# A change to a kernel

A Trainium2 kernel in raw Bass. Each change is traced through the code before it is run; then its result is given, and at the end why.

## The inputs

From the reference program:

~~~python
D_MODEL = 1024
BATCH = 1
SEQ = 2048
DEPTH = 1
DEC_BATCH = 8
DEC_SEQ = 16
PAST_LEN = 256
CHUNK = 64
LEFT_CHUNKS = 8
LEFT_CONTEXT = LEFT_CHUNKS * CHUNK
MIX_WIDTH = D_MODEL
HEAD_DIM = 64
ATT_WIDTH = MIX_WIDTH // 2
RWKV_WIDTH = MIX_WIDTH - ATT_WIDTH
ATT_HEADS = ATT_WIDTH // HEAD_DIM
RWKV_HEADS = RWKV_WIDTH // HEAD_DIM
MAX_REL_DIST = 128
DECAY_LORA = 64
ICLR_LORA = 64
RMS_EPS = 1e-6
GN_EPS = 64e-5
ATT_COLS = 4 * ATT_WIDTH
RWKV_SHIFT_COLS = 3 * RWKV_WIDTH + DECAY_LORA + ICLR_LORA
IN_COLS = ATT_COLS + RWKV_SHIFT_COLS + RWKV_WIDTH
kernel_name = 'hymba_chunkattn_rwkv7_stream_step'
F32 = jnp.float32
_drawn_inputs = setup_inputs
def setup_inputs(seed: int = 0) -> dict:
    key = jax.random.key(seed)
    ks = jax.random.split(key, 24)
    n = lambda i, shape: jax.random.normal(ks[i], shape, F32)
    win = min(LEFT_CONTEXT, PAST_LEN)
    return {
        'x_prompt': n(0, (BATCH, SEQ, D_MODEL)),
        'x_sample': n(1, (DEC_BATCH, DEC_SEQ, D_MODEL)),
        'cache_attn_k': n(2, (DEPTH, DEC_BATCH, ATT_HEADS, win, HEAD_DIM)),
        'cache_attn_v': n(3, (DEPTH, DEC_BATCH, ATT_HEADS, win, HEAD_DIM)),
        'state_rwkv_wkv': 0.1 * n(4, (DEPTH, DEC_BATCH, RWKV_HEADS, HEAD_DIM, HEAD_DIM)),
        'state_rwkv_shift': n(5, (DEPTH, DEC_BATCH, 1, RWKV_SHIFT_COLS)),
        'norm_gain': 1.0 + 0.05 * n(6, (DEPTH, D_MODEL)),
        'w_in': n(7, (DEPTH, D_MODEL, IN_COLS)) * D_MODEL ** -0.5,
        'q_norm_gain': 1.0 + 0.05 * n(8, (DEPTH, HEAD_DIM)),
        'k_norm_gain': 1.0 + 0.05 * n(9, (DEPTH, HEAD_DIM)),
        'rel_pos_bias': 0.1 * n(10, (DEPTH, ATT_HEADS, 2 * MAX_REL_DIST + 1)),
        'shift_mix': jax.random.uniform(ks[11], (DEPTH, RWKV_SHIFT_COLS), F32),
        'decay_base': jax.random.uniform(ks[12], (DEPTH, RWKV_WIDTH), F32, -6.0, -1.0),
        'decay_lora_up': 0.1 * n(13, (DEPTH, DECAY_LORA, RWKV_WIDTH)),
        'iclr_base': 0.1 * n(14, (DEPTH, RWKV_WIDTH)),
        'iclr_lora_up': n(15, (DEPTH, ICLR_LORA, RWKV_WIDTH)) * ICLR_LORA ** -0.5,
        'key_remove_scale': 0.85 + 0.05 * n(16, (DEPTH, RWKV_WIDTH)),
        'key_iclr_scale': 1.0 + 0.05 * n(17, (DEPTH, RWKV_WIDTH)),
        'bonus_scale': 0.1 * n(18, (DEPTH, RWKV_HEADS, HEAD_DIM)),
        'out_norm_gain': 1.0 + 0.05 * n(19, (DEPTH, RWKV_WIDTH)),
        'out_norm_bias': 0.01 * n(20, (DEPTH, RWKV_WIDTH)),
        'w_out': n(21, (DEPTH, MIX_WIDTH, D_MODEL)) * MIX_WIDTH ** -0.5,
    }
def setup_inputs(seed=0):
    import zlib
    import numpy as np
    out = dict(_drawn_inputs(seed))
    spreads = {}
    factors = {'q_norm_gain': 8.0, 'rel_pos_bias': 8.0, 'out_norm_gain': 3.085, 'out_norm_bias': 23.124}
    for name, (base, spread) in spreads.items():
        noise = np.random.default_rng([zlib.crc32(name.encode()), seed]).standard_normal(out[name].shape)
        drawn = base * np.exp(spread * noise) if base else spread * noise
        out[name] = __import__('jax').numpy.asarray(drawn.astype(out[name].dtype))
    for name, factor in factors.items():
        out[name] = (out[name] * factor).astype(out[name].dtype)
    return out
~~~

## The kernel

This version passes the check below. Parts that the changes do not touch are left out, as marked.

~~~python
import math
from contextlib import ExitStack
import concourse.bass as bass
from concourse import mybir
F32 = mybir.dt.float32
F32R = mybir.dt.float32r
ACT = mybir.ActivationFunctionType
ALU = mybir.AluOpType
AX_X = mybir.AxisListType.X
P = 128
D = 1024
KT = D // P
# ... lines 13 to 25 left out
CH = 64
# ... lines 27 to 71 left out
class Shared:
    def __init__(self, nc, ctx):
# ... lines 74 to 76 left out
        def sem(name):
            return ctx.enter_context(nc.semaphore("n_" + name))
# ... lines 79 to 81 left out
        self.consts_loaded = sem("consts_loaded")
# ... lines 83 to 108 left out
GAIN_AT, QK_GAIN_AT, FAR_AT, K_GAIN_AT, ATT_CONST_W = 0, KT, KT + 2, KT + 2 + H, KT + 2 + H + HD
def attention_phase(nc, io, shared):
    with ExitStack() as ctx:
# ... lines 112 to 114 left out
        def sem(name):
            held.append(ctx.enter_context(nc.semaphore("a_" + name)))
            return held[-1]
# ... lines 118 to 157 left out
        consts_loaded, bias_loaded, bias_less, bias_ready = sem("consts_loaded"), sem("bias_loaded"), sem("bias_less"), sem("bias_ready")
# ... lines 159 to 185 left out
        def _(sp):
# ... lines 187 to 225 left out
            sp.dma_start(consts[:], io["att_consts"]).then_inc(consts_loaded, 16)
# ... lines 227 to 273 left out
        def _(pool):
# ... lines 275 to 279 left out
            def split_lo(n):
                pool.wait_ge(x_hi_ready, n + 1)
                wait(pool, proj_ready, 3 * (n - 1))
                nc.gpsimd.tensor_tensor(x_lo[n % 2][:], xT[n % 3][:], x_hi[n % 2][:].bitcast(F32), ALU.subtract).then_inc(x_lo_ready, 1)
# ... lines 284 to 300 left out
            pool.wait_ge(consts_loaded, 16)
            pool.wait_ge(bias_loaded, 32)
            far = consts[:, FAR_AT:FAR_AT + H].rearrange("p (h o) -> p h o", o=1).broadcast_to([P, H, P])
            nc.gpsimd.tensor_tensor(old_bias[:, :, FAR:OLD], old_bias[:, :, FAR:OLD], far, ALU.subtract).then_inc(bias_less, 1)
            nc.gpsimd.tensor_tensor(new_bias[:], new_bias[:], far, ALU.subtract).then_inc(bias_less, 1)
            pool.wait_ge(bias_less, 2)
            nc.gpsimd.memset(old_bias[CH:P, :, 0:CH], MASKED).then_inc(bias_ready, 1)
            nc.gpsimd.memset(new_bias[0:CH, :, P - CH:P], MASKED).then_inc(bias_ready, 1)
# ... lines 309 to 322 left out
        def _(act):
            act.preload_act_table_set(ACT_TABLES)
            def norm_stats(n):
                act.wait_ge(x_loaded, 16 * (n + 1))
                wait(act, x_logms, n)
                nc.scalar.activation(x_tok[:], x_tok[:], ACT.Square, accum_out=sumsq).then_inc(x_sumsq, 1)
# ... lines 329 to 331 left out
                nc.scalar.activation(logms, sumsq, ACT.Ln, scale=1.0 / D, bias=eps).then_inc(x_logms, 1)
                act.wait_ge(x_logms, n + 1)
                nc.scalar.activation(rstd[:, n:n + 1], logms, ACT.Exp, scale=-0.5).then_inc(x_rstd, 1)
# ... lines 335 to 338 left out
            def split_w(k):
                act.wait_ge(w_loaded[k % RAWS], 16 * (k // RAWS + 1))
                nc.scalar.activation(w_hi[:, k, :], w_raw[k % RAWS], ACT.Copy, scale=gainT[:, k:k + 1]).then_inc(w_hi_ready, 1)
            def product(n, g):
                return ps_s[:, g * 512:(g + 1) * 512] if n == 0 else ps_proj[:]
            def read_qk(n, g):
# ... lines 345 to 349 left out
                nc.scalar.activation(qk[:, g, :], product(n, g), ACT.Copy, scale=rstd[:, n:n + 1]).then_inc(proj_read, 1)
            def read_v(n):
# ... lines 352 to 354 left out
                nc.scalar.activation(v[:, n % RING, :], product(n, 2), ACT.Copy, scale=rstd[:, n:n + 1]).then_inc(proj_read, 1)
            def square_qk(n, g):
                act.wait_ge(proj_read, 3 * n + g + 1)
                wait(act, qk_summed, 2 * n + g)
                nc.scalar.activation(qk_sq_out[:], qk[:, g, :], ACT.Square).then_inc(qk_sq, 1)
            def qk_stats(n, g):
                act.wait_ge(qk_summed, 2 * n + g + 1)
                wait(act, qk_scaled, 2 * n + g - 1)
                nc.scalar.activation(qk_rstd[:, g * H:(g + 1) * H], qk_ss[:, g * H:(g + 1) * H], ACT.Ln, scale=1.0 / HD, bias=eps).then_inc(qk_logms, 1)
                act.wait_ge(qk_logms, 2 * n + g + 1)
                nc.scalar.activation(qk_rstd[:, g * H:(g + 1) * H], qk_rstd[:, g * H:(g + 1) * H], ACT.Exp, scale=-0.5).then_inc(qk_rstd_ready, 1)
            def read_qT(n):
                act.wait_ge(qk_turned, 2 * n + 1)
                wait(act, scored, NP * (n - 1))
                nc.scalar.activation(qT[n % 2][:], ps_turn[:].rearrange("p (c n) -> p c n", c=NP), ACT.Copy,
                                     scale=consts[:, QK_GAIN_AT:QK_GAIN_AT + 1]).then_inc(qkT_ready, 1)
            def read_kT(n):
                act.wait_ge(qk_turned, 2 * n + 2)
                wait(act, scored, NP * (n - 1))
                nc.scalar.activation(kT[:, :, n % RING, :], ps_turn[:].rearrange("p (c n) -> p c n", c=NP), ACT.Copy,
                                     scale=consts[:, QK_GAIN_AT + 1:QK_GAIN_AT + 2]).then_inc(qkT_ready, 1)
            def exps(t, c):
# ... lines 377 to 380 left out
                for e in range(2):
                    nc.scalar.activation(probs[s % 2][:, e, lo * P:WIN], probs[s % 2][:, e, lo * P:WIN], ACT.Exp,
                                         bias=neg_max[s % 2][:, e:e + 1],
# ... lines 384 to 404 left out
            act.wait_ge(consts_loaded, 16)
# ... lines 406 to 461 left out
        def _(dve):
            def split_lo():
                dve.wait_ge(x_hi_ready, 1)
                nc.vector.tensor_tensor(x_lo[0][:], xT[0][:], x_hi[0][:].bitcast(F32), ALU.subtract).then_inc(x_lo_ready, 1)
            def split_w(k):
                dve.wait_ge(w_hi_ready, k + 1)
                nc.vector.scalar_tensor_tensor(out=w_lo[:, k, :], in0=w_raw[k % RAWS], scalar=gainT[:, k:k + 1], in1=w_hi[:, k, :].bitcast(F32),
                                               op0=ALU.mult, op1=ALU.subtract).then_inc(w_lo_ready, 1)
            def sum_qk(n, g):
                dve.wait_ge(qk_sq, 2 * n + g + 1)
                wait(dve, qk_rstd_ready, 2 * n + g - 1)
                nc.vector.tensor_reduce(qk_ss[:, g * H:(g + 1) * H], qk_sq_out[:].rearrange("p (h d) -> p h d", h=H), AX_X,
                                        ALU.add).then_inc(qk_summed, 1)
# ... lines 475 to 479 left out
            def bias_and_max(t, c):
# ... lines 481 to 484 left out
                nc.vector.scalar_tensor_tensor(out=out[:, :, OLD:WIN], in0=ps_new, scalar=SCALE, in1=new_bias[:, 2 * c:2 * c + 2, :],
                                               op0=ALU.mult, op1=ALU.add).then_inc(new_biased, 1)
                if lo * P < OLD:
                    nc.vector.scalar_tensor_tensor(out=out[:, :, lo * P:OLD], in0=ps_old[:, :, lo * P:OLD], scalar=SCALE,
                                                   in1=old_bias[:, 2 * c:2 * c + 2, lo * P:OLD], op0=ALU.mult,
                                                   op1=ALU.add).then_inc(old_biased, 1)
# ... lines 491 to 504 left out
            def split_shift_w():
                dve.wait_ge(shared.shift_w_hi, 1)
                nc.vector.tensor_tensor(shared.shift_w_first[1][:, 0], shared.raw[0][:], shared.shift_w_first[0][:, 0].bitcast(F32),
                                        ALU.subtract).then_inc(shared.shift_w_lo, 1)
            def split_shift_x(k):
                dve.wait_ge(shared.shift_x_hi, k + 1)
                nc.vector.tensor_tensor(shared.shift_x_first[1][:, k], shared.shift_x[:, :, k, :], shared.shift_x_first[0][:, k].bitcast(F32),
                                        ALU.subtract).then_inc(shared.shift_x_lo, 1)
            nc.vector.memset(eps, EPS).then_inc(eps_ready, 1)
            split_lo()
            dve.wait_ge(consts_loaded, 16)
# ... lines 516 to 698 left out
def rwkv_projection_phase(nc, io, shared):
    with ExitStack() as ctx:
# ... lines 701 to 703 left out
        def sem(name):
            held.append(ctx.enter_context(nc.semaphore("j_" + name)))
            return held[-1]
# ... lines 707 to 774 left out
        def _(sp):
# ... lines 776 to 818 left out
            for g in range(GROUPS + 1):
                for q, m, c, a, j, i in units(g):
# ... lines 821 to 834 left out
                    if g == GROUPS and c == 4:
# ... lines 836 to 846 left out
                        sp.dma_start(r_consts[:], io["shape_consts"]).then_inc(shared.consts_loaded, 16)
# ... lines 848 to 861 left out
        def _(pool):
# ... lines 863 to 865 left out
            nc.gpsimd.tensor_scalar(rest[:], shift_in[:, :, 0], -1.0, 1.0, ALU.mult, ALU.add).then_inc(rest_ready, 1)
            pool.wait_ge(mix_loaded, 32)
            for q, (g, c, a) in enumerate(SHIFT_UNITS):
# ... lines 869 to 873 left out
                nc.gpsimd.tensor_tensor(v_prev[:], v_prev[:], v_raw[t % 2], ALU.subtract).then_inc(v_less, 1)
# ... lines 875 to 878 left out
                nc.gpsimd.tensor_tensor(v_raw[t % 2], v_prev[:], v_raw[t % 2], ALU.add).then_inc(v_mixed, 1)
# ... lines 880 to 958 left out
        def _(dve):
            def split_w(b):
                dve.wait_ge(w_hi_ready, b + 1)
                nc.vector.tensor_tensor(w_lo[W_ORDER[b]], w_raw[b % 2][:], w_hi[W_ORDER[b]].bitcast(F32), ALU.subtract).then_inc(w_lo_ready, 1)
            def split_x(g, k):
                n, hi = tiles_of(g), x_hi[g % 2]
                dve.wait_ge(x_hi_ready, KT * g + k + 1)
                nc.vector.tensor_tensor(x_lo[g % 2][:, k, 0:n, :], xT[:, 0:n, k, :], hi[:, k, 0:n, :].bitcast(F32),
                                        ALU.subtract).then_inc(x_lo_ready, 1)
            def split_gate_w(i):
                dve.wait_ge(shared.gate_w_hi, i + 1)
                nc.vector.tensor_tensor(gate_lo[:, 0, 2 * i:2 * i + 2, :], w_raw[0][:].rearrange("p k n -> p (k n)").rearrange("p (k n) -> p k n", k=2),
                                        gate_hi[:, 0, 2 * i:2 * i + 2, :].bitcast(F32), ALU.subtract).then_inc(shared.gate_w_lo, 1)
            def split_gate_x():
                dve.wait_ge(shared.gate_x_hi, 2)
                nc.vector.tensor_tensor(gate_x_lo[:], w_raw[1][:], gate_x_hi[:].bitcast(F32), ALU.subtract).then_inc(shared.gate_x_lo, 2)
# ... lines 975 to 979 left out
            for g in range(GROUPS + 1):
                for q, m, c, a, j, i in units(g):
# ... lines 982 to 984 left out
                    if c is not None:
# ... lines 986 to 988 left out
                        last = nc.vector.scalar_tensor_tensor(out=out[j][:, 0:n], in0=ps[j][:, 0:n], scalar=rest[:, b:b + 1],
                                                              in1=part[j][:, 0:n], op0=ALU.mult, op1=ALU.add)
                        if g == GROUPS:
                            last = nc.vector.scalar_tensor_tensor(out=by_stream(out[j][:, n:], SL), in0=by_stream(ps[j][:, n:], SL), scalar=rest[:, b:b + 1],
                                                                  in1=by_stream(part[j][:, 1 + n:], SL + 1)[:, :, 0:SL], op0=ALU.mult, op1=ALU.add)
# ... lines 994 to 1032 left out
def rwkv_phase(nc, io, shared):
    with ExitStack() as ctx:
# ... lines 1035 to 1037 left out
        def sem(name):
            held.append(ctx.enter_context(nc.semaphore("r_" + name)))
            return held[-1]
# ... lines 1041 to 1048 left out
        LN_UP = 65536.0
        NCH = P // CH
# ... lines 1051 to 1053 left out
            return shared.place("r_" + name, shape, word, dt)
        consts, params = shared.consts, shared.params
        kiclr_rest = sb("kiclr_rest", [P, PAIRS])
        xs = shared.xs
# ... lines 1058 to 1064 stand in the diff
        late = sb("late", [P, 4 * NCH * PAIRS * 2 * CH])
        LATE = NCH * PAIRS * 2 * CH
        def second(i, part=0, parts=1):
            size = LATE // parts
            return late[:, i * LATE + part * size:i * LATE + (part + 1) * size]
        ar = [sb("ar", [P, PAIRS, NCH, 2, CH])[:], second(0).rearrange("p (c n k l) -> p c n k l", c=PAIRS, n=NCH, k=2)]
        g_last = sb2("g_last", [P, PAIRS, NS])
        v_tok, v_swap, k_swap, b_tok = (sb2(n, [P, UNITS, HD]) for n in ("v_tok", "v_swap", "k_swap", "b_tok"))
        km, bm = ([sb(n, [P, UNITS, 2, CH])[:], second(i).rearrange("p (m k l) -> p m k l", m=UNITS, k=2)]
                  for i, n in ((1, "km"), (2, "bm")))
        bonus = sb2("bonus", [P, UNITS])
        z_mat, y_mat = ([sb(n, [P, UNITS, CH])[:], second(3, i, 2).rearrange("p (m l) -> p m l", m=UNITS)]
                        for i, n in enumerate(("z_mat", "y_mat")))
        w_mat = w_temp[:].rearrange("p (m l) -> p m l", m=UNITS)
        z_cross, y_cross = at("z_cross", [P, PAIRS, CH], AT_XS1 + XS_TILES * P + PW + P)[:], at("y_cross", [P, PAIRS, CH], AT_SPARE - PAIRS * CH)[:]
# ... lines 1080 to 1092 left out
        gn_eps, ln_back = small[:, 32:33], small[:, 33:34]
        OF_AR = PAIRS * 2 * NB * CH
# ... lines 1095 to 1103 left out
        def const(name, mode=None):
            at, n = CONST_AT[name if mode is None else f"{name}_{mode}"]
            return consts[:, at:at + n]
        ident = const("ident")
# ... lines 1108 to 1115 left out
        def level_cols(n, c):
            return slice(n * 512 + c * CH, n * 512 + (c + 1) * CH)
# ... lines 1118 to 1141 left out
        def chunk(n):
            return slice(n * CH, (n + 1) * CH)
        def units_of(n):
            return slice(n * PAIRS, (n + 1) * PAIRS)
        def cols_of(n):
            return slice(n * PAIRS * HD, (n + 1) * PAIRS * HD)
        params_loaded, xs_loaded, states_loaded = shared.params_loaded, shared.xs_loaded, sem("states_loaded")
# ... lines 1149 to 1155 stand in the diff
            "tanh", "acc", "g_run", "inv_g", "g_last", "kk", "kk_sq", "kk_hi", "kk_lo", "kk_log", "rnorm", "kk_n",
            "ahat", "rhat", "fac", "kmod", "bmul", "bt", "kt", "rkr", "a_eye", "z2", "y2", "z2_crossed",
            "y_sum", "y_centred", "y_sq", "y_var", "y_log", "y_rstd", "y_scaled", "y_gained", "y_based",
# ... lines 1159 to 1170 left out
        JOB_ORDER = ((("bonus", -1), ("decay", 0), ("k_tok", -1), ("B0", -1), ("B1", -1)),
                     (("iclr", 0), ("b_tok", -1), ("K0", -1), ("K1", -1), ("kk_sum", 0)))
# ... lines 1173 to 1200 left out
        def was_written(eng, t, name):
            wait(eng, job_written[name], t)
        def was_read(eng, t, name):
            eng.wait_ge(job_read[name], t + 1)
        def need(eng, t, *names):
            for n in names:
                eng.wait_ge(ready[n], t + 1)
# ... lines 1208 to 1217 stand in the diff
        def out_bank(j):
            return ps_job[0] if j else ps_gate
        gate_blocks = [(j, slice(k, k + 2)) for j in range(2) for k in range(0, KT, 2)]
# ... lines 1221 to 1251 left out
        def runs(ap, mode):
            n, size = (NCH, CH) if mode == "p" else (NS, SL)
# ... lines 1254 to 1265 left out
        def _(sp):
# ... lines 1267 to 1303 left out
            def gates(t, u, mode):
# ... lines 1305 to 1315 left out
                for j in range(2):
                    if t == DEC and j == 1:
                        yield 16
                        need(sp, DEC, "bt", "kt", "rkr")
                        load_go(1, go_loaded[1], go_loaded[1])
                        was_written(sp, DEC + 1, "bonus")
# ... lines 1322 to 1327 left out
                        for name in ("B0", "K0", "B1", "K1", "k_tok", "b_tok"):
                            was_written(sp, DEC + 1, name)
# ... lines 1330 to 1352 left out
            def mix(t, u, mode):
# ... lines 1354 to 1356 left out
                was_written(sp, t - 1, "iclr")
# ... lines 1358 to 1370 left out
            def tail(t, u, mode):
                yield 20.5 if mode == "p" else 45.5 - LAST_TAIL
                need(sp, t, "out")
                for n in range(NCH):
                    rows = io["o_rwkv"][t * P + n * CH:t * P + (n + 1) * CH, :].rearrange("l (c g d) -> g l c d", g=2, d=HD)
# ... lines 1376 to 1393 left out
        def _(pool):
            nc.gpsimd.memset(g_run[:], 1.0).then_inc(set_up, 1)
            nc.gpsimd.memset(state[:], 0.0).then_inc(set_up, 1)
            nc.gpsimd.memset(gn_eps, GN_EPS).then_inc(set_up, 1)
            nc.gpsimd.memset(ln_back, 8 * 0.6931471805599453).then_inc(set_up, 1)
            pool.wait_ge(params_loaded, 16)
            nc.gpsimd.tensor_scalar(kiclr_rest[:], param("key_iclr_scale"), -1.0, 1.0, ALU.mult, ALU.add).then_inc(set_up, 1)
            pool.wait_ge(set_up, 5)
            consts_loaded = shared.consts_loaded
            def mix(t, u, mode):
                yield 13
# ... lines 1405 to 1410 stand in the diff
                nc.gpsimd.tensor_tensor(kk_sq[:], kk[:], kk[:], ALU.mult).then_inc(ready["kk_sq"], 1)
            def front(t, u, mode):
                yield 0
                need(pool, t, "fac")
                past(pool, t, "kt", "rkr")
                nc.gpsimd.tensor_tensor(c4(kmod[:]), xs[u][:, 4:8], c4(fac[:]), ALU.mult).then_inc(ready["kmod"], 1)
                yield 2
                was_written(pool, t, "bonus")
# ... lines 1419 to 1422 left out
                need(pool, t, "kk_n")
                past(pool, t, "bt")
                nc.gpsimd.tensor_tensor(bmul[:], kk_n[:], a_gate[:], ALU.mult).then_inc(ready["bmul"], 1)
                yield 30.3
                pool.wait_ge(consts_loaded, 16)
                was_read(pool, t, "B0")
                was_read(pool, t, "B1")
                nc.gpsimd.tensor_tensor(bm[u][:, :, 0, :], bm[u][:, :, 0, :], repeated(const("eye"), UNITS), ALU.add).then_inc(ready["a_eye"], 1)
            def back(t, u, mode):
                if mode == "s":
                    streams = const("stream_of").rearrange("p (o b q) -> p o b q", o=1, q=1).broadcast_to([P, PAIRS, NB, HD])
                    def of_streams(x, n):
                        return x[:, units_of(n), :].rearrange("p m (o d) -> p m o d", o=1).broadcast_to([P, PAIRS, NB, HD])
                    for n in range(NCH):
# ... lines 1437 to 1441 left out
                        if n == 1:
                            yield 30
                            was_read(pool, t, "bonus")
# ... lines 1445 to 1448 left out
                            nc.gpsimd.tensor_tensor(halves, halves, base, ALU.add).then_inc(ready["y_based"], 1)
# ... lines 1450 to 1452 left out
            def tail(t, u, mode):
# ... lines 1454 to 1456 left out
                was_read(pool, t, "bonus")
# ... lines 1458 to 1472 left out
                nc.gpsimd.tensor_tensor(halves, halves, base, ALU.add).then_inc(ready["y_based"], 1)
                yield 18.3
                need(pool, t, "y_based", "v_bonus")
                nc.gpsimd.tensor_tensor(y_tok[:], y_tok[:], y_sq[:], ALU.add).then_inc(ready["out"], 1)
            def split_x(t):
                wait(pool, gate_written, 2 * t)
                for i in range(2):
                    ks = slice(4 * i, 4 * i + 4)
                    pool.wait_ge(x_hi_ready, 2 * t + i + 1)
                    nc.gpsimd.tensor_tensor(x_lo[:, ks, :], x_raw[t % 2][:, ks, :], x_hi[:, ks, :].bitcast(F32), ALU.subtract).then_inc(x_lo_ready, 1)
            def split_out_w(k):
                pool.wait_ge(shared.out_w_hi, k + 1)
                nc.gpsimd.tensor_tensor(out_lo[:, k, :], out_raw[OUT_RAW[k]][:].rearrange("p k n -> p (k n)"), out_hi[:, k, :].bitcast(F32),
                                        ALU.subtract).then_inc(shared.out_w_lo, 1)
# ... lines 1487 to 1496 left out
                for k in range(4, 6):
                    split_out_w(k)
            tiles(pool, front, back, mix, tail, gates, out=out)
# ... lines 1500 to 1505 stand in the diff
                    act.preload_act_table_set("sigmoid_and_others")
# ... lines 1507 to 1512 stand in the diff
                for c in range(PAIRS):
                    last = nc.scalar.activation(sig[:, pair_cols(c)], ps[:, pair_cols(c)], ACT.Sigmoid, bias=param("decay_base")[:, c:c + 1])
                last.then_inc(read, 1)
                yield 18.2
                ps, read = written(act, t, "iclr")
                past(act, t, "fac", "bmul")
# ... lines 1519 to 1529 stand in the diff
                for c in range(PAIRS):
                    last = nc.scalar.activation(fac[:, pair_cols(c)], a_gate[:, pair_cols(c)], ACT.Identity, bias=kiclr_rest[:, c:c + 1],
                                                scale=param("key_iclr_scale")[:, c:c + 1])
                last.then_inc(ready["fac"], 1)
# ... lines 1534 to 1539 stand in the diff
                    act.wait_ge(dec_copied, 1)
# ... lines 1541 to 1551 stand in the diff
                if t == 0:
                    for j in range(2):
                        act.wait_ge(shared.xs_stored[j], 16 * XS_STORES[j])
                for name, buf in (("k_tok", k_swap), ("b_tok", b_tok)):
# ... lines 1556 to 1589 left out
            def tail(t, u, mode):
# ... lines 1591 to 1593 left out
                nc.scalar.activation(y_sq[:], y_tok[:], ACT.Square).then_inc(ready["y_sq"], 1)
                yield 8.3
                need(act, t, "y_var")
                nc.scalar.activation(y_rstd, y_var, ACT.Ln, scale=1.0 / HD, bias=gn_eps).then_inc(ready["y_log"], 1)
                need(act, t, "y_log")
                nc.scalar.activation(y_rstd, y_rstd, ACT.Exp, scale=-0.5).then_inc(ready["y_rstd"], 1)
# ... lines 1600 to 1605 left out
            def copy_gates(t, j):
                if t == 0 and j == 0:
                    act.wait_ge(shared.shift_stored, 48)
                act.wait_ge(gate_written, 2 * t + 1 + j)
                wait(act, gate_stored[j], 16 * t)
                nc.scalar.activation(gate_out[j][:], ps_gate[:], ACT.Copy).then_inc(gate_copied, 1)
# ... lines 1612 to 1622 left out
            def gates(t, u, mode):
                yield 11.3
                copy_gates(t, 0)
# ... lines 1626 to 1634 left out
                        open_gates(n, go_loaded[n], z_opened)
                    for k in range(2, 5):
                        yield (0, 0, 24.5, 28, 31.5)[k]
                        split_w(k)
# ... lines 1639 to 1652 stand in the diff
            def out(t, u, mode):
                def round_z(n, i):
                    act.wait_ge(z_turned, 2 * n + i + 1)
                    nc.scalar.activation(z_hi[n][:, 4 * i:4 * i + 4, :].rearrange("p k n -> p (k n)"), ps_job[i][:], ACT.Copy).then_inc(z_hi_ready, 1)
# ... lines 1657 to 1679 left out
                    act.wait_ge(y_added, 2 + j + 1)
                    act.dma_start(rows_of(io["y_prompt"], D)[P:2 * P, OUT_X[j]], gate_out[j][:]).then_inc(y_stored[j], 16)
            tiles(act, front, back, mix, tail, gates, first_gates, out)
# ... lines 1683 to 1695 stand in the diff
                nc.vector.tensor_tensor_scan(acc[:], const("run", mode), sig[:], 0.0, ALU.mult, ALU.add).then_inc(ready["acc"], 1)
                yield 23
# ... lines 1698 to 1706 stand in the diff
                g = g[:, :, :, 0:size] if shifted else g[:, :, :, 1:]
                if mode == "p":
                    return nc.vector.tensor_tensor(ar[u][:, :, :, kind, :], by_run(x, mode), g, ALU.mult)
# ... lines 1710 to 1713 left out
            def front(t, u, mode):
# ... lines 1715 to 1718 left out
                if t > 0:
                    yield 1.3
                    bound_norm(t)
                yield 6.3
                need(dve, t, "rnorm", "kk")
                nc.vector.scalar_tensor_tensor(out=kk_n[:], in0=kk[:], scalar=-1.0, in1=kk_n[:], op0=ALU.mult,
                                               op1=ALU.mult).then_inc(ready["kk_n"], 1)
                need(dve, t, "kk_n", "g_run")
                wait(dve, ready["ps_y"], t - 1)
                scaled(u, 0, c4(kk_n[:]), True, mode).then_inc(ready["ahat"], 1)
# ... lines 1729 to 1733 left out
                was_written(dve, t, "B1")
                nc.vector.scalar_tensor_tensor(out=bt[:], in0=bmul[:], scalar=-1.0, in1=inv_g[:], op0=ALU.mult,
                                               op1=ALU.mult).then_inc(ready["bt"], 1)
                yield 17.7
                need(dve, t, "kmod")
                was_written(dve, t, "K1")
                nc.vector.tensor_tensor(kt[:], kmod[:], inv_g[:], ALU.mult).then_inc(ready["kt"], 1)
# ... lines 1741 to 1743 left out
                nc.vector.tensor_copy(g_last[u][:, :, 0:k], runs(g_run, mode)[:, :, :, CH if mode == "p" else SL]).then_inc(ready["g_last"], 1)
                wait(dve, ready["ps_y"], t - 1)
                for name, out, n in (("B0", bm, 0), ("K0", km, 0), ("B1", bm, 1), ("K1", km, 1)):
                    yield GRAM_AT[n] + 1.2
                    ps, read = written(dve, t, name)
                    nc.vector.tensor_tensor(out[u][:, units_of(n)].rearrange("p c k l -> p c (k l)"), c4(ps[:]),
                                            repeated(const("gram", mode), PAIRS), ALU.mult).then_inc(read, 1)
                    if name == "K1":
# ... lines 1752 to 1754 left out
                        nc.vector.tensor_tensor(z_mat[u][:], bm[u][:, :, 0, :], repeated(const("pairs"), UNITS), ALU.mult).then_inc(ready["z2"], 1)
# ... lines 1756 to 1762 left out
            def back(t, u, mode):
                L = LEVELS[mode]
                for l in range(L):
                    level = repeated(const("levels")[:, l * CH:(l + 1) * CH], UNITS)
# ... lines 1767 to 1778 left out
                if mode == "p":
                    for n in range(NCH):
# ... lines 1781 to 1783 left out
                        nc.vector.tensor_tensor(state[:], state[:], ps_s[:, cols_of(n)].rearrange("p (c d) -> p c d", c=PAIRS),
                                                ALU.add).then_inc(s_added, 1)
                        if n == 0:
                            decay_state(t, u, n)
                else:
# ... lines 1789 to 1791 left out
                    stream_cols = const("stream_cols").rearrange("p (o b l) -> p o b l", o=1, b=NB).broadcast_to([P, 2, NB, CH])
                    for n in range(NCH):
# ... lines 1794 to 1796 left out
                        for c in range(PAIRS):
                            src = ar[u][:, c, n].rearrange("p k (o l) -> p k o l", o=1).broadcast_to([P, 2, NB, CH])
                            nc.vector.tensor_tensor(ar_of[:, c], src, stream_cols, ALU.mult).then_inc(ar_masked, 1)
                if mode == "s":
                    need(dve, t, "g_last")
                    dve.wait_ge(states_loaded, 16)
                    for n in range(NCH):
# ... lines 1804 to 1806 left out
                        for i, ps in enumerate((ps_s[:], ps_streams)):
                            x = states[:, 2 * i:2 * i + 2, now, :].rearrange("p c b d -> p c (b d)")
                            last = nc.vector.tensor_tensor(x, x, ps.rearrange("p (c w) -> p c w", c=2), ALU.add)
# ... lines 1810 to 1813 left out
            def tail(t, u, mode):
# ... lines 1815 to 1817 left out
                nc.vector.tensor_reduce(y_sum, heads(ps_y[:]), AX_X, ALU.add).then_inc(ready["y_sum"], 1)
                need(dve, t, "y_sum")
                wait(dve, o_stored, 64 * t)
                nc.vector.scalar_tensor_tensor(out=heads(y_tok[:]), in0=spread(y_sum, HD), scalar=-1.0 / HD, in1=heads(ps_y[:]),
                                               op0=ALU.mult, op1=ALU.add).then_inc(ready["y_centred"], 1)
# ... lines 1823 to 1831 left out
                nc.vector.tensor_reduce(y_var, heads(y_sq[:]), AX_X, ALU.add).then_inc(ready["y_var"], 1)
# ... lines 1833 to 1835 left out
                if mode == "s":
                    yield 8.8
                    need(dve, t, "y_rstd", "y_gained", "y_sq")
                    nc.vector.tensor_tensor(heads(y_tok[:]), rhs[:], spread(y_rstd, HD), ALU.mult).then_inc(ready["y_scaled"], 1)
                    need(dve, t, "y_scaled")
# ... lines 1841 to 1847 stand in the diff
                    nc.vector.tensor_tensor(w_lo[:, j, ks, :], gate_block(x_raw[i % 2][:]), w_hi[:, j, ks, :].bitcast(F32),
                                            ALU.subtract).then_inc(w_lo_ready, 1)
                if t == 1:
                    yield 31.6
                    dve.wait_ge(x_hi_ready, 4)
                    dve.wait_ge(gate_written, 2)
                    nc.vector.tensor_tensor(x_lo[:], x_raw[1][:], x_hi[:].bitcast(F32), ALU.subtract).then_inc(x_lo_ready, 2)
# ... lines 1855 to 1862 left out
            def add_x(n, j):
                dve.wait_ge(y_summed, 2 * n + j + 1)
                dve.wait_ge(x_half_loaded[j], 16 * (n + 1))
                nc.vector.tensor_tensor(gate_out[j][:], gate_out[j][:], out_bank(j)[:], ALU.add).then_inc(y_added, 1)
            def out(t, u, mode):
                def split_w(k):
                    dve.wait_ge(shared.out_w_hi, k + 1)
                    nc.vector.tensor_tensor(out_lo[:, k, :], out_raw[OUT_RAW[k]][:].rearrange("p k n -> p (k n)"), out_hi[:, k, :].bitcast(F32),
                                            ALU.subtract).then_inc(shared.out_w_lo, 1)
                def split_z(n, i):
                    dve.wait_ge(z_hi_ready, 2 * n + i + 1)
                    nc.vector.tensor_tensor(z_lo[n][:, 4 * i:4 * i + 4, :].rearrange("p k n -> p (k n)"), ps_job[i][:],
                                            z_hi[n][:, 4 * i:4 * i + 4, :].rearrange("p k n -> p (k n)").bitcast(F32), ALU.subtract).then_inc(z_lo_ready, 1)
# ... lines 1876 to 1893 left out
                for i in range(2):
                    yield 32 + 2 * i
                    dve.wait_ge(shared.z_first_hi, i + 1)
                    nc.vector.tensor_tensor(x_lo[:, 4 * i:4 * i + 4, :].rearrange("p k n -> p (k n)"), ps_job[1][:],
                                            x_hi[:, 4 * i:4 * i + 4, :].rearrange("p k n -> p (k n)").bitcast(F32), ALU.subtract).then_inc(shared.z_first_lo, 1)
# ... lines 1899 to 1903 left out
        def _(pe):
# ... lines 1905 to 1917 left out
            def mix(t, u, mode):
                yield 15.5
                if t == 0:
                    pe.wait_ge(params_loaded, 16)
                    pe.wait_ge(set_up, 5)
                need(pe, t, "tanh")
                ps_d, done_d = free_bank(t, "decay")
# ... lines 1925 to 1931 left out
                pe.wait_ge(head_sums_ready, 1)
                need(pe, t, "kk_hi", "kk_lo")
                ps, done = free_bank(t, "kk_sum")
                nc.tensor.matmul(ps[:], head_sums[:], kk_hi[:], start=True, stop=False)
                nc.tensor.matmul(ps[:], head_sums[:], kk_lo[:], start=False, stop=True).then_inc(done, 1)
# ... lines 1937 to 1940 left out
            def front(t, u, mode):
                yield 11.5
                pe.wait_ge(shared.consts_loaded, 16)
# ... lines 1944 to 2183 left out
def output_phase(nc, io, shared):
    with ExitStack() as ctx:
        def sb(name, shape, dt=F32):
            return ctx.enter_context(nc.sbuf_tensor("o_" + name, shape, dt))
        def sem(name):
            return ctx.enter_context(nc.semaphore("o_" + name))
        DK = PAST // P
        DW = PAST + P
        BW = DW + P - SL
# ... lines 2193 to 2205 left out
        bias, of_head = sb("bias", [P, BW]), sb("of_head", [P, 2])
# ... lines 2207 to 2234 left out
        def _(sp):
# ... lines 2236 to 2266 left out
            sp.dma_start(bias[:, 0:PAST], io["cache_bias"][:, 0:PAST]).then_inc(new_loaded, 16)
            sp.dma_start(bias[:, DW - SL:DW], io["cache_bias"][:, PAST:PAST + SL]).then_inc(new_loaded, 16)
# ... lines 2269 to 2300 left out
        def _(pool):
# ... lines 2302 to 2305 left out
            nc.gpsimd.memset(bias[:], MASKED).then_inc(bias_masked, 1)
            nc.gpsimd.memset(q_blocks[:], 0.0).then_inc(q_zero, 1)
        @block.scalar
        def _(act):
# ... lines 2310 to 2316 left out
            def exps(b):
                act.wait_ge(max_ready, b + 1)
                wait(act, inv_ready, b)
                nc.scalar.activation(probs[:], probs[:], ACT.Exp, bias=neg_max, accum_out=row_sum).then_inc(p_ready, 1)
# ... lines 2321 to 2334 left out
        def _(dve):
# ... lines 2336 to 2340 left out
            def split_z(n):
                dve.wait_ge(z_hi_ready, n)
                nc.vector.tensor_tensor(z_lo[n % 3][:].rearrange("p k n -> p (k n)"), ps_zT[:],
                                        z_hi[n % 3][:].rearrange("p k n -> p (k n)").bitcast(F32), ALU.subtract).then_inc(z_lo_ready, 1)
            def add(t, j):
# ... lines 2346 to 2350 left out
                nc.vector.tensor_tensor(y_tok[t % 2][:, cols], ps_y[t % 2][:, cols], x_tok[t % 2][:, cols], ALU.add).then_inc(y_ready, 1)
# ... lines 2352 to 2357 left out
            def bias_and_max(b):
# ... lines 2359 to 2363 left out
                nc.vector.scalar_tensor_tensor(out=probs[:, PAST:DW], in0=ps_s[:, PAST:DW], scalar=SCALE,
                                               in1=bias[:, at:at + P], op0=ALU.mult, op1=ALU.add).then_inc(biased, 1)
# ... lines 2366 to 2372 left out
            def normalise(b):
# ... lines 2374 to 2378 left out
                nc.vector.scalar_tensor_tensor(out=o_new[b % 2][:], in0=ps_o[:, HD:2 * HD], scalar=head_inv[:, 1:2],
                                               in1=o_part[:], op0=ALU.mult, op1=ALU.add).then_inc(o_ready, 1)
# ... lines 2381 to 2473 left out
        shared = Shared(nc, ctx)
# ... lines 2475 to 2547 left out
~~~

## The check

Each version is built for the chip and then run in the instruction-level simulator with its race detector on. The run must end, and the outputs must be finite and agree with the reference within bounds. A version can fail by a data race, a semaphore race, a deadlock, NaN or inf, wrong values, a read of memory that it has not written, or a refusal by the build. The simulator fills memory that was never written with NaN and refuses most reads of bytes that still belong to an earlier tile.

## Change 1, to the kernel above

~~~diff
--- before.py
+++ after.py
@@ -1058,7 +1058,7 @@
         th = at("tanh", [HD, P], AT_SPARE + AW)
         TEMPS = ("sig", "acc", "inv_g", "a_gate", "kk", "kk_n", "fac", "kmod", "bmul", "rk", "bt", "kt", "w_mat")
         sig, acc, inv_g, a_gate, kk, kk_n, fac, kmod, bmul, rk, bt, kt, w_temp = (at(n, [P, PW], AT_TEMP + i * PW) for i, n in enumerate(TEMPS))
-        kk_sq = sig
+        kk_sq, first_kk_sq, first_run = sig, bt, kt
         kk_hi, kk_lo = at("kk_hi", [P, PW], AT_XS0 + XS_TILES * P, F32R), at("kk_lo", [P, PW], AT_XS1 + XS_TILES * P, F32R)
         head_sums = at("head_sums", [P, P], AT_XS1 + XS_TILES * P + PW, F32R)
         g_run = sb("g_run", [P, PAIRS, NS * (SL + 1)])
@@ -1149,7 +1149,7 @@
         r_loaded, v_loaded = sems2("r_loaded"), sems2("v_loaded")
         gate_w_loaded, gate_x_loaded, gate_written, gate_copied = shared.gate_w_loaded, shared.gate_x_loaded, sem("gate_written"), sem("gate_copied")
         gate_stored, w_hi_ready, w_lo_ready, x_hi_ready, x_lo_ready = sems2("gate_stored"), shared.gate_w_hi, shared.gate_w_lo, shared.gate_x_hi, shared.gate_x_lo
-        set_up, head_sums_ready = sem("set_up"), sem("head_sums_ready")
+        set_up, run_ready, head_sums_ready = sem("set_up"), sem("run_ready"), sem("head_sums_ready")
         JOBS = ("decay", "iclr", "kk_sum", "k_tok", "b_tok", "B0", "B1", "K0", "K1", "bonus")
         job_written, job_read = ({n: sem(f"{n}_{what}") for n in JOBS} for what in ("written", "read"))
         ready = {n: sem(n + "_ready") for n in (
@@ -1208,10 +1208,11 @@
         def past(eng, t, *names):
             for n in names:
                 wait(eng, ready[n], t)
-        FIRST_GATES = ([(0, 10), (1, 17), (2, 18), (3, 19), (4, 33), (5, 34)],
-                       [(6, 10), (7, 10.5), (8, 12), (9, 19), (10, 27), (11, 28.5)])
+        FIRST_GATES = ([(0, 10), (1, 17), (2, 30), (3, 31), (4, 33), (5, 34)],
+                       [(6, 12), (7, 13), (8, 22), (9, 26.1), (10, 27), (11, 28.5)])
         GATE_BLOCKS = (((1.1, 5), (3.2, 5), (5.2, 5), (7.3, 5), (9.3, 4)), ((13.4, 4), (17.5, 4), (19.6, 4), (23.6, 4), (28.9, 8)))
-        GATE_W_AT = ((13, 14), (14, 15), (23, 23.5), (23.1, 33))
+        FIRST_SPLITS = (4, 5), (6, 7)
+        GATE_W_AT = ((13, 14), (14, 15), (15, 18), (18.5, 23.5))
         OUT_AT = (6.4, 8.4, 10.4, 11, 12, 13, 14, 15, 16, 17, 18, 19, 22, 24, 25, 25.5, 28.5, 30, 33, 34, 36, 37, 38, 39)
         NEXT_TURN_AT = (17, 19)
         OUT_X = tuple(slice(j * 512, (j + 1) * 512) for j in range(2))
@@ -1405,6 +1406,13 @@
                 arrived(pool, t, u)
                 past(pool, t, "kk_hi", "kk_sq", "kk_n")
                 nc.gpsimd.tensor_tensor(c4(kk[:]), xs[u][:, 4:8], spread(param("key_remove_scale"), P), ALU.mult).then_inc(ready["kk"], 1)
+                if t == 0:
+                    need(pool, t, "kk")
+                    nc.gpsimd.tensor_tensor(first_kk_sq[:], kk[:], kk[:], ALU.mult).then_inc(ready["kk_sq"], 1)
+                    nc.gpsimd.memset(first_run[:], 1.0).then_inc(run_ready, 1)
+                    pool.wait_ge(run_ready, 1)
+                    nc.gpsimd.memset(first_run[:].rearrange("p (n l) -> p n l", l=CH)[:, :, 0], 0.0).then_inc(run_ready, 1)
+                    return
                 yield 21.6
                 need(pool, t, "kk", "acc")
                 past(pool, t, "kk_lo")
@@ -1500,6 +1508,15 @@
         @block.scalar
         def _(act):
             act.wait_ge(set_up, 5)
+            def square_keys(t):
+                need(act, t, "kk")
+                was_written(act, t, "kk_sum")
+                nc.scalar.activation(kk_hi[:], kk[:], ACT.Square).then_inc(ready["kk_hi"], 1)
+            def norm_root(t):
+                was_read(act, t, "kk_sum")
+                nc.scalar.activation(kk_n[:], kk_n[:], ACT.Ln, scale=LN_UP).then_inc(ready["kk_log"], 1)
+                need(act, t, "kk_log")
+                nc.scalar.activation(kk_n[:], kk_n[:], ACT.Exp, scale=-0.5, bias=ln_back).then_inc(ready["rnorm"], 1)
             def mix(t, u, mode):
                 yield 12.5
                 if t > 0:
@@ -1507,6 +1524,9 @@
                 arrived(act, t, u)
                 was_written(act, t, "decay")
                 nc.scalar.activation(th[:], xs[u][0:HD, CT - 1, :], ACT.Tanh).then_inc(ready["tanh"], 1)
+                if t == 0:
+                    yield 13.5
+                    square_keys(t)
                 yield 16.6
                 ps, read = written(act, t, "decay")
                 was_written(act, t, "kk_sum")
@@ -1519,11 +1539,9 @@
                 for c in range(PAIRS):
                     last = nc.scalar.activation(a_gate[:, pair_cols(c)], ps[:, pair_cols(c)], ACT.Sigmoid, bias=param("iclr_base")[:, c:c + 1])
                 last.then_inc(read, 1)
-                yield 21.7
-                need(act, t, "kk")
-                was_written(act, t, "kk_sum")
-                nc.scalar.activation(kk_hi[:], kk[:], ACT.Square).then_inc(ready["kk_hi"], 1)
                 if t > 0:
+                    yield 21.7
+                    square_keys(t)
                     yield 27.7
                 was_read(act, t, "iclr")
                 past(act, t, "kmod")
@@ -1534,6 +1552,8 @@
             def front(t, u, mode):
                 yield 1
                 act.preload_act_table_set(ACT_TABLES)
+                if t == 0:
+                    norm_root(t)
                 need(act, t, "acc")
                 past(act, t, "rhat", "ahat", "g_last")
                 if mode == "s":
@@ -1541,11 +1561,9 @@
                 nc.scalar.activation(runs(g_run, mode)[:, :, :, 1:], by_run(c4(acc[:]), mode), ACT.Exp, scale=-KAPPA).then_inc(ready["g_run"], 1)
                 past(act, t, "bt", "kt")
                 nc.scalar.activation(inv_g[:], acc[:], ACT.Exp, scale=KAPPA).then_inc(ready["inv_g"], 1)
-                yield 3.4 if t > 0 else 1.1
-                was_read(act, t, "kk_sum")
-                nc.scalar.activation(kk_n[:], kk_n[:], ACT.Ln, scale=LN_UP).then_inc(ready["kk_log"], 1)
-                need(act, t, "kk_log")
-                nc.scalar.activation(kk_n[:], kk_n[:], ACT.Exp, scale=-0.5, bias=ln_back).then_inc(ready["rnorm"], 1)
+                if t > 0:
+                    yield 3.4
+                    norm_root(t)
                 yield 9.5
                 wait(act, ready["ps_y"], t - 1)
                 wait(act, ready["v_bonus"], t - 1)
@@ -1639,14 +1657,15 @@
                 yield 32.5
                 copy_gates(t, 1)
             def first_gates(t, u, mode):
-                for i in range(4, 8 if t == 0 else 4):
+                if t == 1:
+                    yield 4.95
+                    copy_gates(0, 0)
+                for i in FIRST_SPLITS[t]:
                     yield GATE_W_AT[i - 4][0]
                     j, ks = gate_blocks[i]
                     act.wait_ge(gate_w_loaded[i % 2], 16 * (i // 2 + 1))
                     nc.scalar.activation(w_hi[:, j, ks, :], gate_block(x_raw[i % 2][:]), ACT.Copy).then_inc(w_hi_ready, 1)
                 if t == 1:
-                    yield 4.95
-                    copy_gates(0, 0)
                     yield 28.9
                     copy_gates(0, 1)
                     split_x(1)
@@ -1683,13 +1702,26 @@
         @block.vector
         def _(dve):
             dve.wait_ge(set_up, 5)
-            dve.wait_ge(shared.consts_loaded, 16)
-            nc.vector.tensor_copy(head_sums[:], const("head_ones")).then_inc(head_sums_ready, 1)
             def bound_norm(t):
                 ps, read = written(dve, t, "kk_sum")
                 past(dve, t, "ahat", "bmul")
                 nc.vector.tensor_scalar(kk_n[:], ps[:], 1e-24, None, ALU.max).then_inc(read, 1)
+            def first_mix():
+                yield 14.5
+                need(dve, 0, "kk_hi", "kk_sq")
+                nc.vector.tensor_tensor(kk_lo[:], first_kk_sq[:], kk_hi[:].bitcast(F32), ALU.subtract).then_inc(ready["kk_lo"], 1)
+                yield 14.6
+                dve.wait_ge(run_ready, 2)
+                was_read(dve, 0, "decay")
+                nc.vector.tensor_tensor_scan(acc[:], first_run[:], sig[:], 0.0, ALU.mult, ALU.add).then_inc(ready["acc"], 1)
+                dve.wait_ge(shared.consts_loaded, 16)
+                nc.vector.tensor_copy(head_sums[:], const("head_ones")).then_inc(head_sums_ready, 1)
+                yield 32.45
+                bound_norm(0)
             def mix(t, u, mode):
+                if t == 0:
+                    yield from first_mix()
+                    return
                 yield 20.4
                 was_read(dve, t, "decay")
                 past(dve, t, "g_run", "inv_g")
@@ -1698,9 +1730,6 @@
                 need(dve, t, "kk_hi", "kk_sq")
                 was_written(dve, t, "kk_sum")
                 nc.vector.tensor_tensor(kk_lo[:], kk_sq[:], kk_hi[:].bitcast(F32), ALU.subtract).then_inc(ready["kk_lo"], 1)
-                if t == 0:
-                    yield 32.45
-                    bound_norm(t)
             def scaled(u, kind, x, shifted, mode):
                 g = runs(g_run, mode)
                 size = CH if mode == "p" else SL
@@ -1841,7 +1870,7 @@
                     dve.wait_ge(ready["y_based"], TILES + 1)
                     nc.vector.tensor_tensor(y_tok[:], y_tok[:], w_temp[:], ALU.add).then_inc(ready["out"], 1)
             def first_gates(t, u, mode):
-                for i in range(4, 8 if t == 0 else 4):
+                for i in FIRST_SPLITS[t]:
                     yield GATE_W_AT[i - 4][1]
                     j, ks = gate_blocks[i]
                     dve.wait_ge(w_hi_ready, i + 1)
~~~

### Trace

1. Hunks in order.
   - Names: `first_kk_sq` is `bt`, `first_run` is `kt`. `kk_sq` stays `sig`.
   - A new semaphore `run_ready`.
   - `FIRST_GATES` times, `FIRST_SPLITS`, `GATE_W_AT`.
   - Pool `mix(0)`: square into `bt`, two memsets into `kt`, then return.
   - Act: helpers `square_keys` and `norm_root`. For t=0 the square moves to 13.5 and the root moves ahead of `g_run`.
   - Act `first_gates`: `copy_gates(0, 0)` comes first, with blocks 4,5 at t=0 and 6,7 at t=1.
   - DVE: the start-up `consts_loaded` wait and `head_sums` copy move into `first_mix`, which does kk_lo, scan, head_sums and bound_norm.
   - DVE `first_gates`: the same split of blocks.

2. Names and shapes. The line that defines `bt` and `kt` stands above the aliases. Each is [P, PW], with PW = 4 pairs × 128 = 512. `first_run[:].rearrange("p (n l) -> p n l", l=CH)[:, :, 0]` gives 8 columns: 0, 64, ..., 448. The scan computes state = run·state + sig, so zeros there restart the sum at each 64-token chunk, which is what `const("run", "p")` is for. `pair_cols(c)` and the `NCH = P // CH` runs put chunk starts at those columns. The values match, and all operands are SBUF.

3. Does the second memset race with the first? The Trainium skill warns that consecutive Pool instructions are no barrier between cores. `pool.wait_ge(run_ready, 1)` stands between them. Only one increment is issued by then, so the wait has one meaning. DVE waits for 2 before the scan. The threshold counts both.

4. Is `first_kk_sq` written before its read? Pool does `need(pool, t, "kk")`, then squares `kk` into `bt` and increments `kk_sq` to 1. DVE does `need(dve, 0, "kk_hi", "kk_sq")`, both >= 1, and then subtracts. The old Pool path needed `acc` because `kk_sq` is `sig`. The new destination is `bt`, so that need goes away without exposing `sig`.

5. Later writers of `bt` and `kt`. DVE writes `bt` in front(0), long after kk_lo. In between, `bound_norm(0)` waits for PE's kk_sum, and PE waited on `kk_lo`, so the read of `bt` has completed. DVE writes `kt` after `need(dve, t, "kmod")`. The scan's completion passes through `acc` to Act, to `g_run`, which DVE needs before `ahat`. Both overwrites follow a semaphore chain from the read.

6. Earlier owners of these bytes. Could a store of the projection phase still read them? Act's `xs_stored` wait stands ahead of the writes of `k_swap` and `b_tok`, not of these. The old code wrote `bt` with no such printed wait ahead of it. The placement and the phase ends are left out; Pool already writes neighbouring temporaries (`kk`) at this point. No printed line shows an overlap.

7. Removed waits on DVE. Before, `consts_loaded` preceded everything. Now kk_lo and the scan precede it; neither reads `consts`, since the scan reads `first_run`. `head_sums` is copied after `dve.wait_ge(shared.consts_loaded, 16)`, and later `const("gram", mode)` reads come after it on DVE. PE and Pool hold their own waits on it. kk_lo's own bytes are now written without that wait; the owners before this phase are in left-out placement lines, and `kk_hi` was already written without it by Act.

8. PE's kk_sum: `pe.wait_ge(head_sums_ready, 1)` and `need(pe, t, "kk_hi", "kk_lo")`. All three are produced in `first_mix` or at Act 13.5. Is there a cycle? DVE's scan waits for the decay read by Act at 16.6; Act waits for PE decay, issued from 15.5, needing `tanh` from Act 12.5. PE issues decay ahead of the head_sums wait. There is no cycle.

9. The frame of mix(0) with first_gates(0). Act: tanh 12.5, w_hi block 4 at 13, square 13.5, w_hi block 5 at 14, decay 16.6. DVE: w_lo block 4 at 14 (`w_hi_ready` 5), kk_lo 14.5, scan and head_sums 14.6, w_lo block 5 at 15 (`w_hi_ready` 6), bound_norm 32.45. Act needs nothing from DVE before 16.6 except reloads for blocks 4 and 5, whose buffers were freed in the projection phase. It advances even if the two generators sit in different frames.

10. `kk_n` for t=0. `bound_norm(0)` writes it and increments the kk_sum read. `norm_root(0)` does `was_read`, takes Ln in place, `need` kk_log, then Exp. It now precedes `need(act, t, "acc")`. DVE issued both the scan and bound_norm in `first_mix`, before front(0), and bound_norm depends only on PE. Act therefore gets past. The table set is preloaded just before, as it was.

11. `sig` at t=1. Act's sigmoid overwrites the bytes the t=0 scan read. Act has passed `need(act, 0, "acc")` in front(0). At t=1 Pool writes kk_sq into `sig` after acc reaches 2, and DVE's kk_lo needs `kk_hi` and `kk_sq` of 2. `kk` at t=1 waits `past(..., "kk_hi", "kk_sq", "kk_n")`, covering the early squares. Each counter rises once per tile as before.

12. Gate blocks 6 and 7. Act at t=1: copy 4.95, block 6 at 15, block 7 at 18.5, copy 28.9. DVE: 18 and 23.5, then 31.6. Act's waits are `gate_w_loaded[0]` 64 and `[1]` 64; the `w_hi_ready` thresholds are 7 and 8. Order stays 4,5,6,7, so the cumulative counters mean the same blocks. Act's copy before block 6 needs gate_written 1, whose products (entries 0 to 5) take the first half of the weights. PE entries 8 to 11 now stand at 22, 26.1, 27 and 28.5, which fits hi at 18.5 and lo at 23.5.

13. Could the loader of x for tile 1 deadlock? It reuses `x_raw[1]` and must follow w_lo of block 7, which has moved a frame later. If SP issues that wait before a load that Act or DVE needs earlier in the t=1 frame, the queue would stick. SP's lines there are left out. Act consumes x only in `split_x(1)` after 28.9, leaving room. For `x_raw[0]` and block 6, the cumulative w_lo count of 8 would cover 7.

14. Act's `Square` at t=0 runs under the sigmoid table set before and after the change. Its moved place is still after `arrived` and after tanh. Nothing changes there.

15. Weighing. Every new read has a semaphore from its writer, and the changed restart mask gives the same numbers. The riskiest new access is the scan reading `kt`, closed by `dve.wait_ge(run_ready, 2)`; beside it stands the unseen SP order around blocks 6 and 7. The forecast is a pass, with deadlock or a placement race as the remaining risk.

Verdict before the run: it passes the check (chance of passing: 75 in 100).

### Result

The version passed the check. It also gave the right result on a Trainium2 chip.

## Why change 1 passed

A near version deadlocked:

~~~text
DeadlockException: Deadlock detected!
simulate(): machine quiescent with 5 timeline(s) still parked — deadlock:
  Core 0: ACT waits for PE, PE waits for ACT.
  Core 0: ACT is stuck at I-10279 (EventSemaphore, just before kernel.py:1534): r_decay_written (Sem228) is 1 and must be >= 2. PE I-13650 (Matmult, kernel.py:1955) would add 1, but comes 16 instructions after I-13631, where PE is stuck; 15 more instructions would add to it.
[cut]
~~~

From that version to this one:

~~~diff
--- before.py
+++ after.py
@@ -1658,4 +1658,7 @@
                 copy_gates(t, 1)
             def first_gates(t, u, mode):
+                if t == 1:
+                    yield 4.95
+                    copy_gates(0, 0)
                 for i in FIRST_SPLITS[t]:
                     yield GATE_W_AT[i - 4][0]
@@ -1664,6 +1667,4 @@
                     nc.scalar.activation(w_hi[:, j, ks, :], gate_block(x_raw[i % 2][:]), ACT.Copy).then_inc(w_hi_ready, 1)
                 if t == 1:
-                    yield 4.95
-                    copy_gates(0, 0)
                     yield 28.9
                     copy_gates(0, 1)
~~~

The fragile place is Act's order in `first_gates` at t=1. Its yield numbers act as issue times, but one generator can only run its lines in order. A `yield 4.95` placed after the loop therefore takes effect only after `GATE_W_AT` entries 15 and 18.5. Before the change the t=1 loop was empty (`else 4`), so that placement was harmless.

In the near version, `copy_gates(0, 0)` sits behind blocks 6 and 7, hence behind Act's decay read at 16.6. The message shows that read parked: `r_decay_written` is 1 and must reach 2, the t=1 threshold. Its producer, PE I-13650, comes 16 instructions after I-13631, where PE is stuck. The PE gate lines are left out. Likely I-13631 belongs to the second gate group, whose first entry is `(6, 12)`, ahead of PE's decay at 15.5. It would wait for `gate_copied`, because `copy_gates` empties the single `ps_gate`.

Here `yield 4.95` and `copy_gates(0, 0)` precede the loop. Act issues the copy before it waits for decay, and the cycle is gone. The rule comes from the code and the message: a queue's wait must not precede an instruction that its producer's queue needs before it can reach the producing instruction.

The trace in hindsight. The forecast was right, but no step tested the risk that the near run exposes. Step 12 lists the good order, "copy 4.95, block 6 at 15, block 7 at 18.5", and checks only weights and counters. It never sets the copy against PE's entry at 12 and the decay wait at 16.6. Step 8 tests the decay cycle for t=0 only. Step 15 names the scan reading `kt` as riskiest; that access is closed by `run_ready` 2, yet the near version failed elsewhere. Steps 6 and 7 rested on left-out placement, and steps 9 and 13 on left-out SP lines. The pass settles these doubts for the simulator; the chip run gave the right result but proves no ordering.

To carry over. When work is added to a generator ahead of an earlier-timed yield, check that the later lines are not pushed behind a wait whose producer engine first needs them, here a PSUM evacuation that frees the bank for PE.
